# A change to a kernel

A Trainium2 kernel in Tile for eight cores. Each change is traced through the code before it is run; then its result is given, and at the end why.

## The inputs

From the reference program:

~~~python
D_MODEL = 1024
BATCH = 1
SEQ = 1024
DEPTH = 1
H_A = 4
DK_A = 128
DV_A = 128
W_A = H_A * DV_A
CONV_W = 4
CHUNK = 64
H_B = 4
R_KV = 128
DV_B = 128
W_B = H_B * DV_B
H_IDX = 8
D_IDX = 64
TOPK_MAX = 256
Q_BLOCK = 128
N_BUCKETS = 32
MAX_EXACT = 16
MAX_DIST = 128
EPS = 1e-6
SPLITS = (3 * W_A, W_A, H_A, H_A, H_B * R_KV, R_KV, W_B, H_IDX * D_IDX, D_IDX, H_IDX)
SPLIT_OFFSETS = (3072 // 2, 2048, 2052, 2056, 2568, 2696, 3208, 3720, 3784)
D_IN = 3792
kernel_name = 'hybrid_gdn_dsa_parallel_heads'
_drawn_inputs = setup_float32
def setup_float32(seed: int = 0) -> dict:
    key = jax.random.key(0)
    ks = jax.random.split(key, 16)
    nrm = jax.random.normal
    x = nrm(ks[0], (BATCH, SEQ, D_MODEL), jnp.float32)
    c = nrm(ks[1], (BATCH, D_MODEL), jnp.float32)
    w_ada = nrm(ks[2], (DEPTH, D_MODEL, 3 * D_MODEL), jnp.float32) * (0.5 * D_MODEL ** -0.5)
    b_ada = 0.01 * nrm(ks[3], (DEPTH, 3 * D_MODEL), jnp.float32)
    g_pre = 1.0 + 0.05 * nrm(ks[4], (DEPTH, D_MODEL), jnp.float32)
    w_in = nrm(ks[5], (DEPTH, D_MODEL, D_IN), jnp.float32) * (D_MODEL ** -0.5)
    conv_w = nrm(ks[6], (DEPTH, CONV_W, 3 * W_A), jnp.float32) * (CONV_W ** -0.5)
    a_log = jnp.log(jax.random.uniform(ks[7], (DEPTH, H_A), jnp.float32, 1.0, 16.0))
    dt = jnp.exp(jax.random.uniform(ks[8], (DEPTH, H_A), jnp.float32, math.log(1e-3), math.log(1e-1)))
    dt_bias = dt + jnp.log(-jnp.expm1(-dt))
    g_gdn = 1.0 + 0.05 * nrm(ks[9], (DEPTH, DV_A), jnp.float32)
    g_kv = 1.0 + 0.05 * nrm(ks[10], (DEPTH, R_KV), jnp.float32)
    w_uv = nrm(ks[11], (DEPTH, H_B, R_KV, DV_B), jnp.float32) * (R_KV ** -0.5)
    rel_bias = 0.5 * nrm(ks[12], (N_BUCKETS, H_B), jnp.float32)
    w_out = nrm(ks[13], (DEPTH, W_A + W_B, D_MODEL), jnp.float32) * ((W_A + W_B) ** -0.5)
    g_post = 1.0 + 0.05 * nrm(ks[14], (DEPTH, D_MODEL), jnp.float32)
    return {'x': x, 'c': c, 'w_ada': w_ada, 'b_ada': b_ada, 'g_pre': g_pre, 'w_in': w_in,
            'conv_w': conv_w, 'a_log': a_log, 'dt_bias': dt_bias, 'g_gdn': g_gdn, 'g_kv': g_kv,
            'w_uv': w_uv, 'rel_bias': rel_bias, 'w_out': w_out, 'g_post': g_post}
def setup_float32(seed=0):
    import zlib
    import numpy as np
    out = dict(_drawn_inputs(seed))
    spreads = {}
    factors = {'b_ada': 4.551, 'g_gdn': 3.967, 'g_kv': 7.648, 'rel_bias': 4.409, 'g_post': 3.984}
    for name, (base, spread) in spreads.items():
        noise = np.random.default_rng([zlib.crc32(name.encode()), seed]).standard_normal(out[name].shape)
        drawn = base * np.exp(spread * noise) if base else spread * noise
        out[name] = __import__('jax').numpy.asarray(drawn.astype(out[name].dtype))
    for name, factor in factors.items():
        out[name] = (out[name] * factor).astype(out[name].dtype)
    return out
def setup_inputs():
    return {k: jnp.asarray(v).astype(jnp.bfloat16) for k, v in setup_float32(0).items()}
~~~

## The kernel

This version passes the check below.

~~~python
import math
import numpy as np
import ml_dtypes
import concourse.bass as bass
import concourse.tile as tile
from concourse import mybir
from concourse.kernels.custom_comms.mesh import tile_mesh_allgather_device, tile_mesh_alltoall_device
F = mybir.dt.float32
B = mybir.dt.bfloat16
A = mybir.AluOpType
AF = mybir.ActivationFunctionType
X = mybir.AxisListType.X
GROUPS = [list(range(8))]
EPS = 1e-6
NB = 11
BIG = 1.0e30
def input_shard_spec():
    return {
        "w_ada": (None, None, ("core_a", "core_b", "hbm")),
        "b_ada": (None, ("core_a", "core_b", "hbm")),
    }
def _bucket_onehot():
    d = 1023 - np.arange(2048)
    n = np.maximum(d, 0)
    nf = np.maximum(n, 1).astype(np.float32)
    large = 16 + (np.log(nf / np.float32(16)) / np.float32(math.log(128 / 16)) * np.float32(16)).astype(np.int32)
    large = np.minimum(large, 31)
    b = np.where(n < 16, n, large)
    oh = np.zeros((32, 2048), np.float32)
    oh[b, np.arange(2048)] = (d >= 0)
    return oh
def _consts():
    i = np.arange(128)
    r, c = i[:, None], i[None, :]
    ident = (r == c)
    cols = [ident, ident, ident, ident]
    cols.append(r < c)
    cols.append(r <= c)
    cols.append(c < r)
    for b in (1, 2, 4, 8, 16, 32, 64):
        cols.append(((c // (2 * b) == r // (2 * b)) & (c // b % 2 == 1) & (r // b % 2 == 0)) * (-1.0 if b == 1 else 1.0))
    b = 1
    cols.append(((c // (2 * b) == r // (2 * b)) & (r // b % 2 == 1) & (c // b % 2 == 0)) * -1.0)
    cols.append(r + c == 127)
    cols.append(r == c % 64)
    cols.append(r == 64 + c % 64)
    return np.concatenate([m.astype(np.float32) for m in cols], 1)
def kernel(tc, ins, outs):
    nc = tc.nc
    V, S, G, PE, SP = nc.vector, nc.scalar, nc.gpsimd, nc.tensor, nc.sync
    out = outs[0]
    w_in = ins["w_in"][0].rearrange("(k p) c -> p k c", p=128)
    cb_d = nc.inline_tensor(_consts().astype(ml_dtypes.bfloat16), name="cbf")
    oh_d = nc.inline_tensor(_bucket_onehot().astype(ml_dtypes.bfloat16), name="ohot")
    tri_d = nc.inline_tensor((np.arange(128)[:, None] <= np.arange(128)[None, :]).astype(np.float32), name="tri32")
    ca = np.where(np.arange(1920)[None, :] - 896 > np.arange(128)[:, None], -BIG, 0.0)
    ca_d = nc.inline_tensor(ca.astype(ml_dtypes.bfloat16), name="causal")
    cap = np.where(np.arange(1024) < 256, -1e29, 1e30).astype(np.float32)
    flag = (np.arange(1024) >= 128).astype(np.float32)
    cap_d = nc.inline_tensor(np.stack([cap, flag], 1), name="rowcap")
    w = 0.49 * 2.0 ** -np.arange(1, NB + 1)
    i9 = np.concatenate([np.arange(9), np.stack([-w, w], 1).reshape(-1)])
    i9 = np.tile(i9.astype(np.float32)[None, :], (128, 1))
    i9_d = nc.inline_tensor(i9, name="iota9")
    pid = SP.partition_id()
    with (
        tc.sbuf_pool(name="sb", bufs=1) as sb,
        tc.sbuf_pool(name="wk", bufs=2) as wk,
        tc.psum_pool(name="ps", bufs=1) as ps,
        tc.tile_pool(name="dr", bufs=1, space=bass.MemoryType.DRAM) as dr,
        tc.manual_schedule(engines={mybir.EngineType.SP, mybir.EngineType.PE, mybir.EngineType.Activation, mybir.EngineType.DVE, mybir.EngineType.Pool}),
    ):
        def st(shape, dt, name, tag=None):
            return sb.tile(shape, dt, name=name, tag=tag or name)
        def wt(shape, dt, name, bufs=2, tag=None):
            return wk.tile(shape, dt, name=name, tag=tag or name, bufs=bufs)
        def pa(name, shape=(128, 512), dt=F):
            return ps.tile(list(shape), dt, name=name, tag="pa", bufs=2)
        def pb(name, shape=(128, 1024), dt=F):
            return ps.tile(list(shape), dt, name=name, tag="pb", bufs=2)
        def pc(name, shape=(128, 512), dt=F):
            return ps.tile(list(shape), dt, name=name, tag="pc", bufs=2)
        def after(inst, *deps):
            for d in deps:
                tc.add_manual_dep(inst.ins, d.ins.name, mybir.DependencyInfo(mybir.DependencyClass.Sync, mybir.DependencyReason.DATA), reason="load order")
            return inst
        def behind(dep, inst):
            tc.add_manual_dep(inst.ins, dep.ins.name, mybir.DependencyInfo(mybir.DependencyClass.NoSync, mybir.DependencyReason.DATA), reason="issue order")
            return inst
        def mm(o, l, r, start=True, stop=True, **kw):
            return PE.matmul(o, l, r, start=start, stop=stop, **kw)
        def bc(ap, shape):
            return ap.broadcast_to(shape)
        warm = st([128, 1], F, "warm")
        V.memset(warm[:], 0.0)
        S.activation(out=warm[:], in_=warm[:], func=AF.Silu)
        rows = st([64, 128], B, "rows")
        cb = st([128, 18, 128], B, "cb")
        cbv = cb_d[:].rearrange("p (m c) -> p m c", c=128)
        SP.dma_start(out=rows[0:8, :], in_=ins["c"].rearrange("o (k p) -> (o k) p", p=128))
        S.dma_start(out=cb[:, 0, :], in_=cbv[:, 0, :])
        SP.dma_start(out=rows[8:16, :], in_=ins["g_pre"].rearrange("o (k p) -> (o k) p", p=128))
        S.dma_start(out=rows[16:64, :], in_=ins["conv_w"][0].rearrange("j (t p) -> (j t) p", p=128))
        wada = st([128, 8, 384], B, "wada", tag="u6")
        SP.dma_start(out=wada[:], in_=ins["w_ada"][0].rearrange("(k p) c -> p k c", p=128))
        bada = st([1, 384], B, "bada")
        SP.dma_start(out=bada[:], in_=ins["b_ada"][:, :])
        xr = st([128, 1024], B, "xr")
        SP.dma_start(out=xr[:], in_=ins["x"][0][bass.ds(pid * 128, 128), :])
        xh = st([3, 1024], B, "xh")
        hoff = (pid * 128 + 1021) % 1024
        SP.dma_start(out=xh[:], in_=ins["x"][0][bass.ds(hoff, 3), :])
        capt = st([128, 2], F, "capt")
        SP.dma_start(out=capt[:], in_=cap_d[bass.ds(pid * 128, 128), :])
        gkv = st([128, 128], B, "gkv")
        SP.dma_start(out=gkv[:], in_=ins["g_kv"].broadcast_to([128, 128]))
        ohw = st([32, 1152], B, "ohw", tag="smask")
        SP.dma_start(out=ohw[:], in_=oh_d[:, bass.ds(896 - pid * 128, 1152)])
        relb = st([32, 4], B, "relb")
        SP.dma_start(out=relb[:], in_=ins["rel_bias"][:, :])
        ident = cb[:, 0, :]
        MS, MI, ML = cb[:, 4, :], cb[:, 5, :], cb[:, 6, :]
        ones = st([128, 128], B, "ones")
        V.memset(ones[:], 1.0)
        nhalf = st([128, 16], F, "nhalf")
        V.memset(nhalf[:], -0.5)
        hilo1 = st([1, 2], B, "hilo1")
        V.memset(hilo1[:], 0.0)
        V.memset(hilo1[:, 0:1], 1.0)
        pw2 = st([128, NB + 1], F, "pw2")
        for i in range(NB + 1):
            V.memset(pw2[:, i:i + 1], float(2.0 ** -i))
        junk2 = st([128, 128], B, "junk2")
        def rsqrt(o, ms, n):
            G.tensor_tensor(out=o, in0=ms, in1=nhalf[0:ms.shape[0], 0:n], op=A.pow)
        pt = ps.tile([128, 64], B, name="rowsT", tag="pa", bufs=2)
        PE.transpose(pt[:, 0:16], rows[0:16, :], ident[0:16, 0:16])
        cgw = st([128, 64], F, "cgw")
        V.tensor_copy(out=cgw[:, 0:16], in_=pt[:, 0:16])
        cs = st([128, 8], F, "cs")
        S.activation(out=cs[:], in_=cgw[:, 0:8], func=AF.Silu)
        chl = st([128, 8, 2], B, "chl")
        V.tensor_copy(out=chl[:, :, 0], in_=cs[:])
        V.tensor_tensor(out=chl[:, :, 1], in0=cs[:], in1=chl[:, :, 0], op=A.subtract)
        pm = pa("pm")
        for i in range(3):
            for k in range(8):
                mm(pm[:, 2 * i:2 * i + 2], wada[:, k, 128 * i:128 * i + 128], chl[:, k, :], start=(k == 0), stop=False)
            mm(pm[:, 2 * i:2 * i + 2], bada[:, 128 * i:128 * i + 128], hilo1[:], start=False, stop=True)
        mod = st([128, 3], F, "mod")
        i_mod = V.tensor_reduce(out=mod[:], in_=pm[:, 0:6].rearrange("p (i t) -> p i t", t=2), axis=X, op=A.add)
        modall = st([128, 8, 3], F, "modall")
        tile_mesh_allgather_device(tc, modall[:], mod[:], "R p f -> S p R f", replica_groups=GROUPS)
        mflat = modall[:].rearrange("p r i -> p (r i)")
        gsc = st([128, 8], F, "gsc")
        wG = st([128, 8, 1536], B, "wG", tag="wG")
        wR = st([128, 8, 1672], B, "wR", tag="wR")
        wI = st([128, 8, 592], B, "wI", tag="wI")
        wik2 = st([128, 8, 128], B, "wik2")
        junk = st([128, 1024], B, "junk")
        ss = st([128, 1], F, "ss")
        S.activation(out=junk[:], in_=xr[:], func=AF.Square, accum_out=ss[:])
        ssh = st([3, 1], F, "ssh")
        S.activation(out=junk[0:3, :], in_=xh[:], func=AF.Square, accum_out=ssh[:])
        fsb = st([4, 1152], B, "fsb", tag="KC")
        for i in range(3):
            pf = pc("pf")
            mm(pf[0:4, 0:384], relb[:], ohw[:, 384 * i:384 * i + 384], True, True)
            S.copy(out=fsb[:, 384 * i:384 * i + 384], in_=pf[0:4, 0:384])
        V.tensor_scalar(out=ss[:], in0=ss[:], scalar1=1.0 / 1024, scalar2=EPS, op0=A.mult, op1=A.add)
        V.tensor_scalar(out=ssh[:], in0=ssh[:], scalar1=1.0 / 1024, scalar2=EPS, op0=A.mult, op1=A.add)
        rstd = st([128, 1], F, "rstd")
        rsth = st([3, 1], F, "rsth")
        rsqrt(rstd[:], ss[:], 1)
        rsqrt(rsth[:], ssh[:], 1)
        rhi = st([128, 1], B, "rhi")
        V.tensor_copy(out=rhi[:], in_=rstd[:])
        rlo = st([128, 1], F, "rlo")
        V.tensor_tensor(out=rlo[:], in0=rstd[:], in1=rhi[:], op=A.subtract)
        dhi = st([128, 128], B, "dhi")
        dlo = st([128, 128], B, "dlo")
        dh3 = st([3, 4], B, "dh3")
        V.tensor_scalar(out=dhi[:], in0=ident, scalar1=rstd[:], scalar2=None, op0=A.mult)
        i_dlo = V.tensor_scalar(out=dlo[:], in0=ident, scalar1=rlo[:], scalar2=None, op0=A.mult)
        V.tensor_scalar(out=dh3[:], in0=cb[0:3, 0, 0:4], scalar1=rsth[:], scalar2=None, op0=A.mult)
        ptc = ps.tile([128, 64], B, name="convT", tag="pa", bufs=2)
        PE.transpose(ptc[:], rows[:], ident[0:64, 0:64])
        V.tensor_copy(out=cgw[:, 16:64], in_=ptc[:, 16:64])
        diag = st([128, 48, 128], B, "diag", tag="dg12")
        def mkdiag(i):
            e = V if i < 32 else G
            i = 12 * (i % 4) + (i // 4 + 4) % 12
            return e.tensor_scalar(out=diag[:, i, :], in0=ident, scalar1=cgw[:, 16 + i:17 + i], scalar2=None, op0=A.mult)
        for i in range(8):
            mkdiag(i)
        V.scalar_tensor_tensor(out=gsc[:], in0=mflat[:, 8:16], scalar=1.0, in1=cgw[:, 8:16], op0=A.add, op1=A.mult)
        after(SP.dma_start(out=wI[:, :, 512:584], in_=w_in[:, :, 3720:3792]), i_mod)
        SP.dma_start(out=wI[:, :, 584:592], in_=w_in[:, :, 2048:2056])
        tri = st([128, 128], F, "tri")
        SP.dma_start(out=tri[:], in_=tri_d[:, :])
        dtb = st([128, 4], B, "dtb")
        SP.dma_start(out=dtb[:], in_=ins["dt_bias"].broadcast_to([128, 4]))
        alog = st([128, 4], B, "alog")
        SP.dma_start(out=alog[:], in_=ins["a_log"].broadcast_to([128, 4]))
        SP.dma_start(out=wG[:, :, 512:1024], in_=w_in[:, :, 512:1024])
        SP.dma_start(out=wI[:, :, 0:512], in_=w_in[:, :, 3208:3720])
        SP.dma_start(out=cb[:, 1:18, :], in_=cbv[:, 1:18, :])
        hhi = st([128, 8, 132], B, "hhi")
        hlo = st([128, 8, 128], B, "hlo", tag="hlo")
        h32 = st([128, 8, 128], F, "h32", tag="h32")
        px = pb("px")
        for k in range(8):
            o = px[:, k * 128:k * 128 + 128]
            mm(o, xr[:, k * 128:k * 128 + 128], dhi[:], True, False)
            mm(o, xr[:, k * 128:k * 128 + 128], dlo[:], False, True)
        pxh = pc("pxh")
        for k in range(8):
            mm(pxh[:, 4 * k:4 * k + 4], xh[:, k * 128:k * 128 + 128], dh3[:], True, True)
        def hrow(k):
            src = px[:, k * 128:k * 128 + 128]
            if k % 2 == 0:
                V.tensor_scalar(out=h32[:, k, :], in0=src, scalar1=gsc[:, k:k + 1], scalar2=mflat[:, k:k + 1], op0=A.mult, op1=A.add)
            else:
                S.activation(out=h32[:, k, :], in_=src, func=AF.Identity, scale=gsc[:, k:k + 1], bias=mflat[:, k:k + 1])
        def hhl(k):
            S.copy(out=hhi[:, k - 1:k + 1, 4:132], in_=h32[:, k - 1:k + 1, :])
            V.tensor_tensor(out=hlo[:, k - 1:k + 1, :], in0=h32[:, k - 1:k + 1, :], in1=hhi[:, k - 1:k + 1, 4:132], op=A.subtract)
        for k in (0, 1, 2, 3):
            hrow(k)
        hrow(4)
        hhl(1)
        hrow(5)
        hrow(6)
        hhl(3)
        hrow(7)
        hhl(5)
        hhl(7)
        G.tensor_copy(out=wik2[:, :, 0:64], in_=wI[:, :, 512:576])
        i_wik = G.tensor_copy(out=wik2[:, :, 64:128], in_=wI[:, :, 512:576])
        def qdiags():
            for t in range(4):
                G.tensor_tensor(out=diag[:].rearrange("p (j t) c -> p j t c", j=4)[:, :, t, :], in0=bc(ident[:, None, :], [128, 4, 128]), in1=bc(cgw[:, 16:64].rearrange("p (j t) -> p j t", j=4)[:, :, t:t + 1], [128, 4, 128]), op=A.mult)
        hh = st([128, 8, 4], F, "hh")
        V.tensor_tensor(out=hh[:], in0=pxh[:, 0:32].rearrange("p (k t) -> p k t", t=4), in1=bc(gsc[:, :, None], [128, 8, 4]), op=A.mult)
        V.tensor_tensor(out=hh[:], in0=hh[:], in1=bc(mflat[:, 0:8, None], [128, 8, 4]), op=A.add)
        V.memset(hhi[:, :, 0:1], 0.0)
        V.tensor_scalar(out=hhi[:, :, 1:4], in0=hh[:, :, 0:3], scalar1=capt[:, 1:2], scalar2=None, op0=A.mult)
        for i in range(8, 16):
            mkdiag(i)
        S.activation(out=warm[:], in_=warm[:], func=AF.Exp)
        payi = st([128, 128], B, "payi")
        payc = st([128, 256], B, "payc")
        pik = pc("pik")
        piw = pc("piw")
        for k in range(8):
            mm(pik[:, 0:128], wik2[:, k, :], hhi[:, k, 4:132], k == 0, False)
            mm(pik[:, 0:128], wik2[:, k, :], hlo[:, k, :], False, k == 7)
        for k in range(8):
            mm(piw[:, 8:16], hhi[:, k, 4:132], wI[:, k, 584:592], k == 0, k == 7)
        for k in range(8):
            mm(piw[:, 0:8], hhi[:, k, 4:132], wI[:, k, 576:584], k == 0, False)
            mm(piw[:, 0:8], hlo[:, k, :], wI[:, k, 576:584], False, k == 7)
        hiT = st([128, 128], B, "hiT")
        S.copy(out=hiT[:], in_=pik[:, 0:128])
        ba = st([128, 8], F, "ba")
        V.tensor_copy(out=ba[:], in_=piw[:, 8:16])
        V.tensor_copy(out=payi[0:64, :], in_=hiT[0:64, :])
        i_payi = V.tensor_tensor(out=payi[64:128, :], in0=pik[64:128, 0:128], in1=hiT[64:128, :], op=A.subtract)
        after(SP.dma_start(out=wG[:, :, 1024:1536], in_=w_in[:, :, 1024:1536]), i_payi)
        SP.dma_start(out=wG[:, :, 0:512], in_=w_in[:, :, 0:512])
        KI = st([128, 8, 128], B, "KI")
        tile_mesh_allgather_device(tc, KI[:], payi[:], "R p f -> S p R f", replica_groups=GROUPS)
        SP.dma_start(out=wR[:, :, 1032:1160], in_=w_in[:, :, 2568:2696])
        SP.dma_start(out=wR[:, :, 520:1032], in_=w_in[:, :, 2056:2568])
        caus = st([128, 1024], B, "caus")
        SP.dma_start(out=caus[:], in_=ca_d[:, bass.ds(896 - pid * 128, 1024)])
        iota9 = st([128, 9 + 2 * NB], F, "iota9")
        SP.dma_start(out=iota9[:], in_=i9_d[:, :])
        za = st([128, 4], F, "za")
        V.tensor_tensor(out=za[:], in0=ba[:, 4:8], in1=dtb[:], op=A.add)
        zab = st([128, 4], F, "zab")
        V.tensor_reduce(out=zab[:], in_=za[:, :, None], axis=X, op=A.max, apply_absolute_value=True)
        iw = st([128, 8], F, "iw")
        V.tensor_scalar(out=iw[:], in0=piw[:, 0:8], scalar1=float(8 ** -0.5 * 64 ** -0.5), scalar2=None, op0=A.mult)
        for i in range(16, 24):
            mkdiag(i)
        ea = st([128, 4], F, "ea")
        S.activation(out=ea[:], in_=alog[:], func=AF.Exp)
        S.activation(out=zab[:], in_=zab[:], func=AF.Exp, scale=-1.0)
        btan = st([128, 4], F, "btan")
        S.activation(out=btan[:], in_=ba[:, 0:4], func=AF.Exp, scale=-1.0)
        S.activation(out=zab[:], in_=zab[:], func=AF.Ln, bias=1.0)
        S.activation(out=warm[:], in_=warm[:], func=AF.Silu)
        V.scalar_tensor_tensor(out=za[:], in0=za[:], scalar=0.0, in1=zab[:], op0=A.max, op1=A.add)
        gg = st([128, 4], F, "gg")
        V.scalar_tensor_tensor(out=gg[:], in0=za[:], scalar=-1.0, in1=ea[:], op0=A.mult, op1=A.mult)
        beta = st([128, 4], F, "beta")
        V.tensor_scalar(out=btan[:], in0=btan[:], scalar1=1.0, scalar2=None, op0=A.add)
        V.reciprocal(beta[:], btan[:])
        uT = st([128, 12, 132], B, "uT")
        y = st([128, 12, 128], B, "y")
        pus = {}
        def proj(sl):
            if sl % 4 == 0:
                pus[0] = pb("pu")
            tt = (sl + 4) % 12
            o = pus[0][:, 256 * (sl % 4):256 * (sl % 4) + 132]
            for k in range(8):
                mm(o, wG[:, k, 128 * tt:128 * tt + 128], hhi[:, k, :], k == 0, k == 7)
            if sl % 4 == 3:
                (S.copy if sl > 3 else V.tensor_copy)(out=uT[:, sl - 3:sl + 1, :], in_=pus[0][:].rearrange("p (t c) -> p t c", c=256)[:, :, 0:132])
        def conv(sl):
            if sl % 4 == 0:
                pus[1] = pb("pcv")
            for j in range(4):
                mm(pus[1][:, 128 * (sl % 4):128 * (sl % 4) + 128], uT[:, sl, 1 + j:129 + j], diag[:, 12 * j + (sl + 4) % 12, :], j == 0, j == 3)
            if sl % 4 == 3:
                S.activation(out=y[:, sl - 3:sl + 1, :].rearrange("p a b -> p (a b)"), in_=pus[1][:, 0:512], func=AF.Silu)
        iqh = st([128, 512], B, "iqh")
        iql = st([128, 512], B, "iql")
        Q1 = st([128, 2, 2, 256], B, "Q1")
        Q2 = st([128, 2, 2, 256], B, "Q2")
        def rsq2(o, ms):
            G.tensor_scalar(out=o, in0=ms, scalar1=EPS, scalar2=None, op0=A.add)
            rsqrt(o, o, ms.shape[1])
        def iqmm(u):
            piq = pc("piq")
            for t in range(2):
                for k in range(8):
                    w = wI[:, k, 256 * u + 128 * t:256 * u + 128 * t + 128]
                    mm(piq[:, 128 * t:128 * t + 128], w, hhi[:, k, 4:132], k == 0, False)
                    mm(piq[:, 128 * t:128 * t + 128], w, hlo[:, k, :], False, k == 7)
            return piq
        def iqsplit(u, piq):
            S.copy(out=iqh[:, 256 * u:256 * u + 256], in_=piq[:, 0:256])
            V.tensor_tensor(out=iql[:, 256 * u:256 * u + 256], in0=piq[:, 0:256], in1=iqh[:, 256 * u:256 * u + 256], op=A.subtract)
        def iqstack(u):
            sel = pb("sel")
            cs_ = slice(256 * u, 256 * u + 256)
            mm(sel[:, 0:256], cb[:, 16, :], iqh[:, cs_])
            mm(sel[:, 256:512], cb[:, 17, :], iqh[:, cs_])
            mm(sel[:, 512:768], cb[:, 16, :], iql[:, cs_])
            mm(sel[:, 768:1024], cb[:, 17, :], iql[:, cs_])
            S.copy(out=Q1[:, u, :, :].rearrange("p a b -> p (a b)"), in_=sel[:, 0:512])
            V.tensor_copy(out=Q2[:, u, :, :].rearrange("p a b -> p (a b)"), in_=sel[:, 512:1024])
        acct = st([128, 1024], F, "acct", tag="gp")
        def unit(i):
            t, c = i // 2, i % 2
            pp2 = pb("pe")
            tl = slice(128 * (t % 2), 128 * (t % 2) + 128)
            for o in range(2):
                po = pp2[:, 512 * o:512 * o + 512]
                mm(po, Q1[:, t // 2, o, tl], KI[:, 4 * c:4 * c + 4, :], True, False)
                mm(po, Q2[:, t // 2, o, tl], KI[:, 4 * c:4 * c + 4, :], False, True)
            r = wt([128, 1024], F, "relu", 2)
            S.activation(out=r[:], in_=pp2[:], func=AF.Relu)
            a = acct[:, 512 * c:512 * c + 512]
            for o in range(2):
                h = 2 * t + o
                if h == 0:
                    V.tensor_scalar(out=a, in0=r[:, 0:512], scalar1=iw[:, 0:1], scalar2=None, op0=A.mult)
                else:
                    V.scalar_tensor_tensor(out=a, in0=r[:, 512 * o:512 * o + 512], scalar=iw[:, h:h + 1], in1=a, op0=A.mult, op1=A.add)
        for sl in range(4):
            proj(sl)
        for i in range(24, 32):
            mkdiag(i)
        ssq = st([128, 8], F, "ssq")
        rqk = st([128, 8], F, "rqk")
        fac = st([128, 5, 4], F, "fac")
        qkb = st([128, 3, 4, 128], B, "qkb")
        kv = st([128, 4, 256], B, "kv")
        kg = st([128, 4, 128], B, "kg")
        dg = st([128, 4, 128], B, "dg")
        T3 = st([128, 3, 4, 128], B, "T3")
        junk3 = st([128, 128], B, "junk3")
        def norms(y0, c0):
            for i in range(4):
                if i < 2 or y0 == 8:
                    S.activation(out=junk2[:], in_=y[:, y0 + i, :], func=AF.Square, accum_out=ssq[:, c0 + i:c0 + i + 1])
                else:
                    V.tensor_tensor_reduce(out=junk3[:], in0=y[:, y0 + i, :], in1=y[:, y0 + i, :], scale=1.0, scalar=0.0, op0=A.mult, op1=A.add, accum_out=ssq[:, c0 + i:c0 + i + 1])
            rsq2(rqk[:, c0:c0 + 4], ssq[:, c0:c0 + 4])
        def flip(i, e):
            ptt = pa("ptt", (128, 4, 128), B)
            for h in range(4):
                PE.transpose(ptt[:, h, :], qkb[:, i, h, :], ident)
            (S.copy if e == "S" else V.tensor_copy)(out=T3[:, i, :, :], in_=ptt[:])
        iqsplit(0, iqmm(0))
        for sl in range(4):
            conv(sl)
        norms(0, 4)
        pg = pa("pg")
        for h in range(4):
            mm(pg[:, 128 * h:128 * h + 128], bc(gg[:, h:h + 1], [128, 128]), tri[:], True, True)
        pgc = pa("pgc")
        mm(pgc[:, 0:4], tri[:], gg[:], True, True)
        gc = st([128, 8], F, "gc")
        V.tensor_copy(out=gc[:, 0:4], in_=pgc[:, 0:4])
        V.tensor_copy(out=gc[:, 4:8], in_=pg[:].rearrange("p (h j) -> p h j", h=4)[:, :, 127])
        d1 = wt([128, 4, 128], F, "d1", 1, tag="tht")
        V.tensor_tensor(out=d1[:], in0=pg[:].rearrange("p (h j) -> p h j", h=4), in1=bc(gc[:, 0:4, None], [128, 4, 128]), op=A.subtract)
        ngc = st([128, 8], F, "ngc")
        V.tensor_tensor(out=ngc[:, 0:4], in0=gc[:, 4:8], in1=gc[:, 0:4], op=A.subtract)
        iqstack(0)
        egl = st([128, 8], F, "egl")
        S.activation(out=egl[:], in_=gc[:], func=AF.Exp)
        S.activation(out=d1[:], in_=d1[:], func=AF.Abs)
        e1 = st([128, 4, 128], B, "e1")
        S.activation(out=e1[:], in_=d1[:], func=AF.Exp, scale=-1.0)
        ekg = st([128, 4], F, "ekg")
        S.activation(out=ekg[:], in_=ngc[:, 0:4], func=AF.Exp)
        V.tensor_tensor(out=fac[:, 1, :], in0=rqk[:, 4:8], in1=beta[:], op=A.mult)
        for h in range(4):
            V.tensor_scalar(out=qkb[:, 1, h, :], in0=y[:, h, :], scalar1=rqk[:, 4 + h:5 + h], scalar2=None, op0=A.mult)
        for h in range(4):
            V.tensor_scalar(out=qkb[:, 2, h, :], in0=y[:, h, :], scalar1=fac[:, 1, h:h + 1], scalar2=None, op0=A.mult)
        piq1 = iqmm(1)
        flip(1, "S")
        flip(2, "V")
        ghl = st([128, 2, 8], B, "ghl")
        G.tensor_copy(out=ghl[:, 0, :], in_=mflat[:, 16:24])
        G.tensor_tensor(out=ghl[:, 1, :], in0=mflat[:, 16:24], in1=ghl[:, 0, :], op=A.subtract)
        gp = st([128, 1024], F, "gp", tag="h32")
        pgts = []
        iqsplit(1, piq1)
        for g in range(2):
            pgt = pc("pgt")
            pgts.append(pgt)
            for k in range(4):
                for j in range(2):
                    mm(pgt[:, 128 * k:128 * k + 128], bc(ghl[:, j, 4 * g + k:4 * g + k + 1], [128, 128]), ident, j == 0, j == 1)
        EU = st([128, 4, 256], B, "EU")
        EL = st([128, 4, 128], B, "EL")
        EY = st([128, 4, 128], B, "EY")
        E0 = st([128, 4, 128], B, "E0")
        for o_, m_ in ((EL[:], 14), (E0[:], 8), (EY[:], 7)):
            V.tensor_tensor(out=o_, in0=e1[:], in1=bc(cb[:, m_, None, :], [128, 4, 128]), op=A.mult)
        pl = pa("pl")
        for h in range(4):
            mm(pl[:, 128 * h:128 * h + 128], T3[:, 2, h, :], T3[:, 1, h, :])
        pu1 = pa("pu1")
        for h in range(4):
            mm(pu1[:, 128 * h:128 * h + 128], T3[:, 1, h, :], T3[:, 2, h, :])
        Tms, Yms = [], []
        UA = st([128, 4, 256], B, "UA")
        Um = st([128, 6, 4, 128], B, "Um", tag="u6")
        T4, Y4 = qkb[:, 2, :, :], qkb[:, 1, :, :]
        fourh = lambda t: t[:].rearrange("p (h c) -> p h c", h=4)
        idb = bc(ident[:, None, :], [128, 4, 128])
        V.tensor_tensor(out=T4, in0=fourh(pl), in1=EL[:], op=A.mult)
        V.tensor_tensor(out=Um[:, 0, :, :], in0=fourh(pu1), in1=E0[:], op=A.mult)
        V.tensor_tensor(out=T4, in0=T4, in1=idb, op=A.add)
        V.tensor_tensor(out=Y4, in0=fourh(pu1), in1=EY[:], op=A.mult)
        V.tensor_tensor(out=EU[:, :, 0:128], in0=e1[:], in1=bc(cb[:, 4, None, :], [128, 4, 128]), op=A.mult)
        V.tensor_tensor(out=Y4, in0=Y4, in1=idb, op=A.add)
        Tms, Yms = [T4[:, 0:2, :], T4[:, 2:4, :]], [Y4[:, 0:2, :], Y4[:, 2:4, :]]
        iqstack(1)
        for g in range(2):
            S.copy(out=gp[:, 512 * g:512 * g + 512], in_=pgts[g][:])
        unit(0)
        unit(1)
        V.tensor_tensor(out=UA[:, :, 0:128], in0=pu1[:].rearrange("p (h c) -> p h c", h=4), in1=EU[:, :, 0:128], op=A.mult)
        V.tensor_tensor(out=fac[:, 2, :], in0=fac[:, 1, :], in1=egl[:, 0:4], op=A.mult)
        V.tensor_tensor(out=fac[:, 3, :], in0=rqk[:, 4:8], in1=ekg[:], op=A.mult)
        for lv in range(1, 6):
            (V if lv < 3 else G).tensor_tensor(out=Um[:, lv, :, :], in0=UA[:, :, 0:128], in1=bc(cb[:, 8 + lv, None, :], [128, 4, 128]), op=A.mult)
        dgl = st([128, 4, 128], B, "dgl")
        def gscale(o, i_, f):
            G.tensor_tensor(out=o, in0=i_, in1=bc(f[:, :, None], [128, 4, 128]), op=A.mult)
        gscale(dgl[:], idb, egl[:, 4:8])
        gscale(dg[:], idb, egl[:, 0:4])
        qdiags()
        G.tensor_tensor(out=EU[:, :, 128:256], in0=e1[:], in1=bc(MI[:, None, :], [128, 4, 128]), op=A.mult)
        KC = st([128, 8, 256], B, "KC")
        bias = st([128, 4, 1024], B, "bias")
        fdr = dr.tile([4, 1152], B, name="fdr")
        fap = fdr[:]
        ckss = st([128, 1], F, "ckss")
        ckr = st([128, 1], F, "ckr")
        ckraw = st([128, 128], F, "ckraw")
        def ckv1():
            pck = pb("pck")
            for k in range(8):
                mm(pck[:, 0:128], hhi[:, k, 4:132], wR[:, k, 1032:1160], k == 0, k == 7)
            S.activation(out=junk2[:], in_=pck[:, 0:128], func=AF.Square, scale=float(128 ** -0.5), accum_out=ckss[:])
            S.copy(out=ckraw[:], in_=pck[:, 0:128])
            rsq2(ckr[:], ckss[:])
        def ckv2():
            V.scalar_tensor_tensor(out=payc[:, 0:128], in0=ckraw[:], scalar=ckr[:], in1=gkv[:], op0=A.mult, op1=A.mult)
            pct = ps.tile([128, 128], B, name="pct", tag="pb", bufs=2)
            PE.transpose(pct[:], payc[:, 0:128], ident)
            S.copy(out=payc[:, 128:256], in_=pct[:])
            tile_mesh_allgather_device(tc, KC[:], payc[:], "R p f -> S p R f", replica_groups=GROUPS)
        def moreloads():
            SP.dma_start(out=fdr[:], in_=fsb[:])
            SP.dma_start(out=bias[:], in_=bass.AP(fap.tensor, fap.offset, [[1, 128], [1152, 4], [1, 1024]]))
            SP.dma_start(out=wR[:, :, 0:512], in_=w_in[:, :, 1536:2048])
            SP.dma_start(out=wR[:, :, 1160:1672], in_=w_in[:, :, 2696:3208])
            SP.dma_start(out=ggdn[:], in_=ins["g_gdn"].broadcast_to([128, 128]))
            SP.dma_start(out=gpost[:], in_=ins["g_post"].broadcast_to([128, 1024]))
            SP.dma_start(out=wuv[:], in_=ins["w_uv"][0].rearrange("h r d -> r h d"))
        ggdn = st([128, 128], B, "ggdn")
        gpost = st([128, 1024], B, "gpost")
        wuv = st([128, 4, 128], B, "wuv")
        qbT = st([128, 512], B, "qbT")
        pqs = {}
        def qb(t):
            if t == 0:
                pqs[0] = pb("pqb")
            for k in range(8):
                mm(pqs[0][:, 128 * t:128 * t + 128], wR[:, k, 520 + 128 * t:648 + 128 * t], hhi[:, k, 4:132], k == 0, k == 7)
            if t == 3:
                S.mul(out=qbT[:], in_=pqs[0][:, 0:512], mul=float(128 ** -0.5))
        zA = st([128, 4, 128], F, "za_")
        zB = st([128, 4, 128], F, "zb_")
        def zproj(j, part):
            c0 = (0, 1160)[j]
            if part == 0:
                pqs[1] = (pb, pa)[j]("pz", (128, 512))
            o = pqs[1][:]
            for k in range(2 * part, 2 * part + 2):
                mm(o, hhi[:, k, 4:132], wR[:, k, c0:c0 + 512], k == 0, k == 7)
        def qprep1():
            for h in range(4):
                S.activation(out=qkb[:, 0, h, :], in_=y[:, 8 + h, :], func=AF.Copy, scale=fac[:, 0, h:h + 1])
        def qprep2():
            ptt = pa("ptt", (128, 4, 128), B)
            for h in range(4):
                PE.transpose(ptt[:, h, :], qkb[:, 0, h, :], ident)
            S.copy(out=T3[:, 0, :, :], in_=ptt[:])
        def attn():
            pua = pa("pua")
            for h in range(4):
                mm(pua[:, 128 * h:128 * h + 128], T3[:, 1, h, :], T3[:, 0, h, :])
            S.copy(out=qkb[:, 1, :, :], in_=pua[:].rearrange("p (h c) -> p h c", h=4))
            G.tensor_tensor(out=UA[:, :, 128:256], in0=qkb[:, 1, :, :], in1=EU[:, :, 128:256], op=A.mult)
        def kvprep():
            gscale(kv[:, :, 128:256], y[:, 4:8, :], beta[:])
        def dgprep():
            gscale(kg[:], y[:, 0:4, :], fac[:, 3, :])
            gscale(kv[:, :, 0:128], y[:, 0:4, :], fac[:, 2, :])
        wout = st([128, 8, 1024], B, "wout", tag="wG")
        wov = ins["w_out"][0].rearrange("(k p) c -> p k c", p=128)
        R = st([128, 4], F, "R")
        rec = st([128, 1], F, "rec")
        sbf = st([128, 1024], B, "sbf", tag="sbf")
        sshf = st([128, 1024], F, "sshf", tag="sshf")
        jmt = st([128, 2, 1024], F, "jmt", tag="wI")
        cnt = st([128, 1], F, "cnt")
        smask = st([128, 1024], B, "smask", tag="smask")
        mids = [0.0]
        def rowmax():
            for c in range(2):
                V.tensor_reduce(out=R[:, c:c + 1], in_=acct[:, 512 * c:512 * c + 512], axis=X, op=A.max, apply_absolute_value=True)
            V.tensor_tensor(out=R[:, 2:3], in0=R[:, 0:1], in1=R[:, 1:2], op=A.max)
            V.tensor_scalar(out=R[:, 3:4], in0=R[:, 2:3], scalar1=1e-30, scalar2=1.0 / 0.49, op0=A.max, op1=A.mult)
            V.reciprocal(rec[:], R[:, 3:4])
            V.scalar_tensor_tensor(out=sbf[:], in0=acct[:], scalar=rec[:], in1=caus[:], op0=A.mult, op1=A.add)
        def shift():
            G.tensor_tensor(out=sshf[:], in0=acct[:], in1=bc(R[:, 2:3], [128, 1024]), op=A.add)
            G.tensor_tensor(out=sshf[:], in0=sshf[:], in1=caus[:], op=A.add)
        def bisect(i):
            mid = mids[0]
            V.tensor_scalar(out=junk[:], in0=sbf[:], scalar1=mid if i == 0 else mid[:], scalar2=-256.5, op0=A.is_ge, op1=A.add, accum_out=cnt[:])
            st_ = iota9[:, 9 + 2 * i:11 + 2 * i]
            if i < NB - 1:
                if i > 0:
                    ab = wt([128, 2], F, "ab")
                    V.tensor_tensor(out=ab[:], in0=bc(mid[:], [128, 2]), in1=st_, op=A.add)
                else:
                    ab = st_
                lo_, hi_ = ab[:, 0:1], ab[:, 1:2]
            else:
                ab = wt([128, 2], F, "ab")
                V.tensor_tensor(out=ab[:, 1:2], in0=mid[:], in1=iota9[:, 9 + 2 * i - 1:10 + 2 * i - 1], op=A.add)
                lo_, hi_ = mid[:], ab[:, 1:2]
            m2 = wt([128, 1], F, "mid")
            V.tensor_scalar(out=m2[:], in0=cnt[:], scalar1=lo_, scalar2=hi_, op0=A.max, op1=A.min)
            mids[0] = m2
        def topfinish():
            hi = mids[0]
            V.tensor_scalar(out=junk[:], in0=sbf[:], scalar1=hi[:], scalar2=0.0, op0=A.is_ge, op1=A.add, accum_out=cnt[:])
            top = st([128, 9], F, "top")
            cand = st([128, 1024], F, "cand", tag="gp")
            V.scalar_tensor_tensor(out=cand[:], in0=sbf[:], scalar=hi[:], in1=sshf[:], op0=A.is_lt, op1=A.mult)
            V.max(out=top[:, 1:9], in_=cand[:])
            V.tensor_scalar(out=top[:, 0:1], in0=top[:, 1:2], scalar1=float(1.0 + 2.0 ** -23), scalar2=None, op0=A.mult)
            m = st([128, 1], F, "m")
            V.tensor_scalar(out=m[:], in0=cnt[:], scalar1=-1.0, scalar2=256.0, op0=A.mult, op1=A.add)
            V.tensor_scalar(out=m[:], in0=m[:], scalar1=8.0, scalar2=0.0, op0=A.min, op1=A.max)
            thr = st([128, 1], F, "thr")
            sel9 = st([128, 9], F, "sel9")
            V.scalar_tensor_tensor(out=sel9[:], in0=iota9[:, 0:9], scalar=m[:], in1=top[:], op0=A.is_equal, op1=A.mult, accum_out=thr[:])
            V.tensor_scalar(out=thr[:], in0=thr[:], scalar1=capt[:, 0:1], scalar2=-1e29, op0=A.min, op1=A.max)
            V.tensor_scalar(out=smask[:], in0=sshf[:], scalar1=thr[:], scalar2=-BIG, op0=A.is_lt, op1=A.mult)
        L = lambda f, *a: (lambda: f(*a))
        fills = [
            [L(moreloads), L(unit, 2), L(unit, 3)], [L(unit, 4)],
            [L(unit, 5)], [L(unit, 6), L(ckv1)],
            [L(unit, 7)], [L(proj, 4), L(proj, 5)],
            [L(proj, 6), L(proj, 7)], [L(rowmax), L(conv, 4), L(conv, 5), L(conv, 6), L(conv, 7), L(dgprep), L(shift)],
            [L(bisect, 0), L(kvprep), L(qb, 0)], [L(ckv2), L(qb, 1)],
            [L(bisect, 1), L(qb, 2)], [],
        ]
        pend = [None, None]
        for lv in range(6):
            for g in range(2):
                pp = (pa, pc)[g]("pp", (128, 256))
                for h in range(2):
                    mm(pp[:, 128 * h:128 * h + 128], Um[:, lv, 2 * g + h, :], Tms[g][:, h, :])
                Pm = wt([128, 2, 128], B, "Pm", 4)
                S.mul(out=Pm[:].rearrange("p a b -> p (a b)"), in_=pp[:], mul=-1.0)
                pend[g] = Pm
            for f in fills[2 * lv]:
                f()
            for g in range(2):
                pk = (pa, pc)[g]
                Tm, Ym, Pm = Tms[g], Yms[g], pend[g]
                if lv < 5:
                    T2 = wt([128, 2, 128], B, "Tm", 4)
                    pt2 = pk("pt2", (128, 256))
                    for h in range(2):
                        o = pt2[:, 128 * h:128 * h + 128]
                        mm(o, ident, Tm[:, h, :], True, False)
                        mm(o, Ym[:, h, :], Pm[:, h, :], False, True)
                    S.copy(out=T2[:].rearrange("p a b -> p (a b)"), in_=pt2[:])
                    Tms[g] = T2
                Y2 = wt([128, 2, 128], B, "Ym", 4)
                py = pk("py", (128, 256))
                for h in range(2):
                    o = py[:, 128 * h:128 * h + 128]
                    mm(o, ident, Ym[:, h, :], True, False)
                    mm(o, Pm[:, h, :], Ym[:, h, :], False, True)
                S.copy(out=Y2[:].rearrange("p a b -> p (a b)"), in_=py[:])
                Yms[g] = Y2
            for f in fills[2 * lv + 1]:
                f()
        wn = st([128, 4, 128], B, "wn")
        uu = st([128, 4, 128], B, "uu")
        for g in range(2):
            pw = pa("pw")
            for hh_ in range(2):
                mm(pw[:, 256 * hh_:256 * hh_ + 256], Yms[g][:, hh_, :], kv[:, 2 * g + hh_, :])
            pv = pw[:].rearrange("p (h c) -> p h c", h=2)
            S.mul(out=wn[:, 2 * g:2 * g + 2, :], in_=pv[:, :, 0:128], mul=-1.0)
            S.copy(out=uu[:, 2 * g:2 * g + 2, :], in_=pv[:, :, 128:256])
        qb(3)
        bisect(2)
        bisect(3)
        sA = st([128, 8, 192], B, "sA")
        pMt = pa("pMt")
        for h in range(4):
            o = pMt[:, 128 * h:128 * h + 128]
            mm(o, ident, dgl[:, h, :], True, False)
            mm(o, wn[:, h, :], kg[:, h, :], False, True)
        pB = pa("pB")
        for h in range(4):
            mm(pB[:, 128 * h:128 * h + 128], kg[:, h, :], uu[:, h, :])
        sA2 = sA[:].rearrange("p (h t) c -> p h t c", t=2)
        S.copy(out=sA2[:, :, :, 0:128], in_=bc(pMt[:].rearrange("p (h c) -> p h c", h=4)[:, :, None, :], [128, 4, 2, 128]))
        S.copy(out=sA[:, :, 128:192], in_=pB[:].rearrange("p (d c) -> p d c", d=8))
        rA = st([128, 8, 192], B, "rA")
        tile_mesh_alltoall_device(tc, rA[:], sA[:], replica_groups=GROUPS)
        G.tensor_tensor(out=gp[:], in0=gp[:], in1=gpost[:], op=A.mult)
        for sl in range(8, 12):
            proj(sl)
        sS = st([128, 8, 64], B, "sS")
        V.memset(sS[:, 0, :], 0.0)
        bisect(4)
        i_sc = S.copy(out=sS[:, 1, :], in_=rA[:, 0, 128:192])
        after(SP.dma_start(out=wout[:, 0:4, :], in_=wov[:, 0:4, :]), i_sc)
        for n in range(1, 7):
            pS = pc("pS")
            mm(pS[:, 0:64], ident, rA[:, n, 128:192], True, False)
            mm(pS[:, 0:64], rA[:, n, 0:128], sS[:, n, :], False, True)
            S.copy(out=sS[:, n + 1, :], in_=pS[:, 0:64])
            if n < 5:
                conv(n + 7)
                zproj(0, n - 1)
        rS = st([128, 8, 64], B, "rS")
        tile_mesh_alltoall_device(tc, rS[:], sS[:], replica_groups=GROUPS)
        norms(8, 0)
        S.activation(out=zA[:].rearrange("p a b -> p (a b)"), in_=pqs[1][:], func=AF.Silu)
        G.tensor_scalar(out=fac[:, 0, :], in0=rqk[:, 0:4], scalar1=float(128 ** -0.5), scalar2=None, op0=A.mult)
        G.tensor_tensor(out=zA[:], in0=zA[:], in1=bc(ggdn[:, None, :], [128, 4, 128]), op=A.mult)
        for i in range(4):
            zproj(1, i)
        S.activation(out=zB[:].rearrange("p a b -> p (a b)"), in_=pqs[1][:], func=AF.Silu)
        S.activation(out=warm[:], in_=warm[:], func=AF.Exp)
        for i in range(5, NB):
            bisect(i)
        topfinish()
        rmx = st([128, 4], F, "rmx")
        nrm = st([128, 4], F, "nrm")
        rsm = st([128, 4], F, "rsm")
        rin = st([128, 4], F, "rin")
        ob = st([128, 8, 128], B, "ob")
        oT = st([128, 512], B, "oT")
        oTT = st([128, 8, 128], B, "oTT")
        lgs = {}
        PTs = wt([128, 2, 8, 128], B, "PTs", 2, tag="relu")
        PX = [wt([128, 2, 1024], B, "PX0", 2, tag="relu"), st([128, 2, 1024], B, "PX1", tag="gp")]
        def logits(h):
            lg = lgs[h] = pb("lg")
            for c in range(2):
                o = lg[:, 512 * c:512 * c + 512]
                mm(o, qbT[:, 128 * h:128 * h + 128], KC[:, 4 * c:4 * c + 4, 128:256], True, False)
                mm(o, cb[:, 15, :], bias[:, h, 512 * c:512 * c + 512], False, True)
        def rowmx(h):
            jm = jmt[:, h % 2, :]
            V.tensor_tensor_reduce(out=jm, in0=lgs[h][:], in1=smask[:], scale=1.0, scalar=-BIG, op0=A.add, op1=A.max, accum_out=rmx[:, h:h + 1])
            V.tensor_scalar(out=nrm[:, h:h + 1], in0=rmx[:, h:h + 1], scalar1=-1.0, scalar2=None, op0=A.mult)
        def softmax(h):
            jm = jmt[:, h % 2, :]
            S.activation(out=PX[h // 2][:, h % 2, :], in_=jm, func=AF.Exp, bias=nrm[:, h:h + 1], accum_out=rsm[:, h:h + 1])
        def flipP(h):
            P, PT = PX[h // 2][:, h % 2, :], PTs[:, h % 2, :, :]
            ptp = pc("ptp", (128, 8, 128), B)
            for n in range(8):
                PE.transpose(ptp[:, n, :], P[:, 128 * n:128 * n + 128], ident)
            V.tensor_copy(out=PT[:, 0:4, :], in_=ptp[:, 0:4, :])
            S.copy(out=PT[:, 4:8, :], in_=ptp[:, 4:8, :])
        def av(h):
            PT = PTs[:, h % 2, :, :]
            po2 = pa("po2", (128, 256))
            for n in range(8):
                mm(po2[:, 0:128], KC[:, n, 0:128], PT[:, n, :], n == 0, n == 7)
            S.copy(out=oT[:, 128 * h:128 * h + 128], in_=po2[:, 0:128])
            V.reciprocal(rin[:, h:h + 1], rsm[:, h:h + 1])
            mm(po2[:, 128:256], oT[:, 128 * h:128 * h + 128], wuv[:, h, :])
            V.scalar_tensor_tensor(out=ob[:, 4 + h, :], in0=po2[:, 128:256], scalar=rin[:, h:h + 1], in1=zB[:, h, :], op0=A.mult, op1=A.mult)
        def delta():
            po_ = pc("po_")
            for h in range(4):
                o = po_[:, 128 * h:128 * h + 128]
                mm(o, UA[:, h, 128:256], uu[:, h, :], True, False)
                i_po = mm(o, QT[:, h, :], rS[:, 2 * h:2 * h + 2, :], False, True)
            after(SP.dma_start(out=wout[:, 4:8, :], in_=wov[:, 4:8, :]), i_po)
            for h in range(4):
                S.activation(out=junk2[:], in_=po_[:, 128 * h:128 * h + 128], func=AF.Square, scale=float(128 ** -0.5), accum_out=oss[:, h:h + 1])
            rsq2(ors[:], oss[:])
            lgs["o"] = po_
        def delta2():
            po_ = lgs["o"]
            for h in range(4):
                V.scalar_tensor_tensor(out=ob[:, h, :], in0=po_[:, 128 * h:128 * h + 128], scalar=ors[:, h:h + 1], in1=zA[:, h, :], op0=A.mult, op1=A.mult)
        def flipO(g):
            ptt = pc("ptt2", (128, 4, 128), B)
            for h in range(4):
                PE.transpose(ptt[:, h, :], ob[:, 4 * g + h, :], ident)
            (S.copy if g else V.tensor_copy)(out=oTT[:, 4 * g:4 * g + 4, :], in_=ptt[:])
        oss = st([128, 4], F, "oss")
        ors = st([128, 4], F, "ors")
        logits(0)
        logits(1)
        qprep1()
        qprep2()
        rowmx(0)
        softmax(0)
        rowmx(1)
        logits(2)
        attn()
        softmax(1)
        rowmx(2)
        logits(3)
        pq = pc("pq")
        for h in range(4):
            o = pq[:, 128 * h:128 * h + 128]
            mm(o, qkb[:, 0, h, :], dg[:, h, :], True, False)
            mm(o, wn[:, h, :], UA[:, h, 128:256], False, True)
        QT = st([128, 4, 128], B, "QT")
        S.copy(out=QT[:].rearrange("p a b -> p (a b)"), in_=pq[:])
        softmax(2)
        rowmx(3)
        flipP(0)
        softmax(3)
        delta()
        av(0)
        flipP(1)
        av(1)
        delta2()
        flipP(2)
        flipO(0)
        av(2)
        flipP(3)
        pmb = pb("pmx")
        pmx = [pmb[:, 0:512], pmb[:, 512:1024]]
        for c in range(2):
            for k in range(4):
                mm(pmx[c], oTT[:, k, :], wout[:, k, 512 * c:512 * c + 512], k == 0, False)
        av(3)
        flipO(1)
        for c in range(2):
            for k in range(4, 8):
                mm(pmx[c], oTT[:, k, :], wout[:, k, 512 * c:512 * c + 512], False, k == 7)
        mss = st([128, 4], F, "mss")
        mg = st([128, 1024], F, "mg", tag="sshf")
        for c in range(2):
            S.activation(out=junk[:, 0:512], in_=pmx[c], func=AF.Square, accum_out=mss[:, c:c + 1])
            V.tensor_tensor(out=mg[:, 512 * c:512 * c + 512], in0=pmx[c], in1=gp[:, 512 * c:512 * c + 512], op=A.mult)
        V.tensor_tensor(out=mss[:, 2:3], in0=mss[:, 0:1], in1=mss[:, 1:2], op=A.add)
        V.tensor_scalar(out=mss[:, 3:4], in0=mss[:, 2:3], scalar1=1.0 / 1024, scalar2=EPS, op0=A.mult, op1=A.add)
        mrs = st([128, 1], F, "mrs")
        rsqrt(mrs[:], mss[:, 3:4], 1)
        ov = out[0].rearrange("(r p) d -> p r d", p=128)
        for c in range(2):
            fb = st([128, 512], B, "fb%d" % c)
            V.scalar_tensor_tensor(out=fb[:], in0=mg[:, 512 * c:512 * c + 512], scalar=mrs[:], in1=xr[:, 512 * c:512 * c + 512], op0=A.mult, op1=A.add)
            fall = st([128, 8, 512], B, "fall%d" % c, tag=("dg12" if c == 0 else "wI"))
            tile_mesh_allgather_device(tc, fall[:], fb[:], "R p f -> S p R f", replica_groups=GROUPS, stream=c)
            (S if c else SP).dma_start(out=ov[:, :, 512 * c:512 * c + 512], in_=fall[:])
~~~

## The check

Each version is built for the chip and then run in the instruction-level simulator with its race detector on. The run must end, and the outputs must be finite and agree with the reference within bounds. A version can fail by a data race, a semaphore race, a deadlock, NaN or inf, wrong values, a read of memory that it has not written, or a refusal by the build. The simulator fills memory that was never written with NaN and refuses most reads of bytes that still belong to an earlier tile. Tile gives a tile its slot at its first write; tiles of one tag take their slots in the order in which the code first writes them, while other ready work may be reordered; a deadlock over slots is found when the kernel is built.

## Change 1, to the kernel above

~~~diff
--- before.py
+++ after.py
@@ -4,6 +4,7 @@
 import concourse.bass as bass
 import concourse.tile as tile
 from concourse import mybir
+from concourse.replica_groups import get_cc_xor_peer_info
 from concourse.kernels.custom_comms.mesh import tile_mesh_allgather_device, tile_mesh_alltoall_device
 F = mybir.dt.float32
 B = mybir.dt.bfloat16
@@ -804,9 +805,19 @@
         mrs = st([128, 1], F, "mrs")
         rsqrt(mrs[:], mss[:, 3:4], 1)
         ov = out[0].rearrange("(r p) d -> p r d", p=128)
+        fbs = [st([128, 512], B, "fb%d" % c) for c in range(2)]
+        falls = [st([128, 8, 512], B, "fall%d" % c, tag=("dg12" if c == 0 else "wI")) for c in range(2)]
         for c in range(2):
-            fb = st([128, 512], B, "fb%d" % c)
-            V.scalar_tensor_tensor(out=fb[:], in0=mg[:, 512 * c:512 * c + 512], scalar=mrs[:], in1=xr[:, 512 * c:512 * c + 512], op0=A.mult, op1=A.add)
-            fall = st([128, 8, 512], B, "fall%d" % c, tag=("dg12" if c == 0 else "wI"))
-            tile_mesh_allgather_device(tc, fall[:], fb[:], "R p f -> S p R f", replica_groups=GROUPS, stream=c)
-            (S if c else SP).dma_start(out=ov[:, :, 512 * c:512 * c + 512], in_=fall[:])
+            V.scalar_tensor_tensor(out=fbs[c][:], in0=mg[:, 512 * c:512 * c + 512], scalar=mrs[:], in1=xr[:, 512 * c:512 * c + 512], op0=A.mult, op1=A.add)
+        with tc.collective(replica_groups=GROUPS, shared_outs=[f[:] for f in falls], sems=2) as cc:
+            for arm in tc.SwitchCoreId([mybir.EngineType.Pool], n=128):
+                r = arm.logical % 8
+                to = get_cc_xor_peer_info(arm.logical, r, node_id_4=arm.node_id_4)
+                for c in range(2):
+                    cc.remote_dma(falls[c][:, r, :], fbs[c][:], remote_sem=cc.sems[c], pid=to.peer_pid, routing_id=to.peer_routing_id, dma_engine_mask=to.peer_dma_mask)
+                if r == 0:
+                    total = sum(get_cc_xor_peer_info(arm.logical + q, q, node_id_4=arm.node_id_4).peer_dma_mask.bit_count() for q in range(8))
+                    for c in range(2):
+                        cc.wait_inc(cc.sems[c], total, acquire=[falls[c][:]])
+        for c in range(2):
+            (S if c else SP).dma_start(out=ov[:, :, 512 * c:512 * c + 512], in_=falls[c][:])
~~~

### Trace

1. The diff, in order.
   - Import hunk: adds `get_cc_xor_peer_info`.
   - Tail, allocation: `fb0`/`fb1` ([128,512] bf16) and `fall0`/`fall1` ([128,8,512] bf16, tags `dg12` and `wI`) are now allocated in lists before the loop.
   - Tail, compute: both `V.scalar_tensor_tensor` run first, into `fbs[0]` and `fbs[1]`.
   - Tail, exchange: the two `tile_mesh_allgather_device` calls go. In their place is one `tc.collective` with two semaphores and both `falls` as `shared_outs`, with a 128-arm switch on Pool.
   - Tail, store: `(S if c else SP).dma_start(out=ov[...], in_=falls[c][:])` moves to a loop after the collective.

2. Space. `fall0` takes 8·512·2 = 8192 bytes per partition, in the slot of `diag` at 48·128·2 = 12288. `fall1` takes 8192, in `wI` with 8·592·2 = 9472 for `wI` and 2·1024·4 = 8192 for `jmt`. Shapes and tags match the earlier ones, and `fb0`/`fb1` keep their names and sizes. No growth arises.

3. Does allocating `fall1` early displace a live `jmt`? A slot is given at first write, and the last user of `jmt` is `softmax(3)`, which precedes this code. `diag` is last read by `conv(11)`, also earlier. On the local core the slots can be released before the collective.

4. Vector operands. `fbs[c]` gets `mg[:, 512c:512c+512]` times `mrs` plus `xr[:, 512c:512c+512]`. All are [128,512] in SBUF with a [128,1] fp32 scalar, exactly as in the removed lines. Both halves are written before any remote send reads them. This is legal.

5. Which cores send where? In the arm for `arm.logical` = L, `r = arm.logical % 8`, and the peer comes from `get_cc_xor_peer_info(arm.logical, r, ...)`. By its name the peer is L xor r.
   - L=0: r=0, peer 0.
   - L=1: r=1, peer 1^1 = 0.
   - L=5: r=5, peer 5^5 = 0.
   - L=7: r=7, peer 7^7 = 0.
   - L=13 on another chip: r=5, peer 8, the first core of that chip.

   Each core runs only its own arm, and that arm has no loop over peers. So each core issues one remote DMA per half, always to rank 0 of its group.

6. What arrives at rank 0? Core r writes `falls[c][:, r, :]`, so slots 0 to 7 are filled by cores 0 to 7, each [128,512] from `fbs[c]`. Source and destination shapes agree, and the eight destinations are disjoint. With `ov = out[0].rearrange("(r p) d -> p r d", p=128)`, slot r is rows 128r to 128r+127, which is core r's shard of `x`. Rank 0 assembles the right tensor.

7. Does the wait on rank 0 count correctly? `total` sums, for q = 0 to 7, the bit count of the mask for `get_cc_xor_peer_info(arm.logical + q, q)`. With r = 0, that is sender base+q and xor q, the same argument pairs that the senders use. If each send raises the remote semaphore once per engine in its mask, the sum equals all eight sends. Each half has its own semaphore, so half 1 cannot fill half 0's count. The helper's body is not printed, so one increment per mask bit is taken from the matching arguments only. The Trainium skill's DMA page says that participating engines finish independently and that only the full count means the data has landed; waiting for the whole sum respects that.

8. Can a sender write into rank 0's slot while rank 0 still uses the earlier tile there? `shared_outs=[f[:] for f in falls]` hands both destinations to the collective. Its readiness handshake is inside the builder and not printed. No printed line shows a missing edge, so no finding rests here.

9. Could the switch stall? Ranks 1 to 7 only send in their arms and, as far as `cc.wait_inc` goes, wait for nothing. Rank 0 sends to itself, then waits for increments that every other arm issues without conditions. There is no cycle: the senders' inputs do not depend on rank 0's wait. The two sends of an arm read different tiles.

10. Who writes `falls` on ranks 1 to 7? The removed `tile_mesh_allgather_device(tc, fall[:], fb[:], ...)` filled all eight slots on every core. In the new code the only writes are the `cc.remote_dma` destinations, and step 5 sends every one of them to rank 0. Not even the core's own shard is placed locally: on L=3, `fbs[c]` goes to core 0 slot 3, and core 3's own `falls[c][:, 3, :]` receives nothing. So on ranks 1 to 7 all 8192 bytes per partition of both tiles are unwritten under that name.

11. Are those bytes read there? The final loop stands outside the switch and outside `if r == 0`. Every core runs `dma_start(out=ov[:, :, 512 * c:512 * c + 512], in_=falls[c][:])`. On core 1, the `fall0` read covers bytes last written as `diag` (`dg12`), and `fall1` covers bytes last written as `jmt` or `wI`. The checker refuses most reads of bytes that still belong to an earlier tile. `shared_outs` declares an output but puts no data on those cores.

12. Might the read be harmless because only rank 0's output is compared? The printed code does not show which cores' `out` is compared. The arms' asymmetry suggests a deliberate gather to one core. Even then the stores on the other seven cores still read tiles that no core fills. If the simulator let the read through, their outputs would hold old `diag` and `jmt` bit patterns in place of the result.

13. Is there a race on ranks 1 to 7? They have no `wait_inc`, but no remote write targets them either, so nothing is unordered with their stores. The removed waits matter only through the absent data.

14. Weighing. The sends, count and layout on rank 0 look consistent, and no stall or space refusal is visible. The fault met first is the store's read of `falls` on ranks 1 to 7, which holds on every schedule. Wrong values on those cores come second. What remains uncertain is whether cores other than rank 0 are checked for such reads. The forecast is a failure by a read of bytes still belonging to an earlier tile.

Verdict before the run: it reads memory that it has not written, or goes out of bounds (chance of passing: 30 in 100).

### Result

The version read memory that it had not written, or went out of bounds.

~~~text
concourse.bass_interp.WorkerFailure: Worker process crashed during simulation: 2 (exit code 1), 3 (exit code 1), 4 (exit code 1), 5 (exit code 1), 6 (exit code 1), 7 (exit code 1), 8 (exit code 1)
Worker 2 raised RuntimeError: Attempt to read data for sbuf tensor fall0_1570 (id: 207) accessed memory that's potentially conflicting with
- diag_241 (line 75, id: 43)
(The other workers' errors are in this exception's `raised`, and on stderr.)
~~~

## Why change 1 failed

Another version passed the same check. Against the failing version:

~~~diff
--- before.py
+++ after.py
@@ -795,6 +795,9 @@
         for c in range(2):
             for k in range(4, 8):
                 mm(pmx[c], oTT[:, k, :], wout[:, k, 512 * c:512 * c + 512], False, k == 7)
+        falls = [st([128, 8, 512], B, "fall%d" % c, tag=("dg12" if c == 0 else "wI")) for c in range(2)]
+        for c in range(2):
+            G.memset(falls[c][:], 0.0)
         mss = st([128, 4], F, "mss")
         mg = st([128, 1024], F, "mg", tag="sshf")
         for c in range(2):
@@ -806,7 +809,6 @@
         rsqrt(mrs[:], mss[:, 3:4], 1)
         ov = out[0].rearrange("(r p) d -> p r d", p=128)
         fbs = [st([128, 512], B, "fb%d" % c) for c in range(2)]
-        falls = [st([128, 8, 512], B, "fall%d" % c, tag=("dg12" if c == 0 else "wI")) for c in range(2)]
         for c in range(2):
             V.scalar_tensor_tensor(out=fbs[c][:], in0=mg[:, 512 * c:512 * c + 512], scalar=mrs[:], in1=xr[:, 512 * c:512 * c + 512], op0=A.mult, op1=A.add)
         with tc.collective(replica_groups=GROUPS, shared_outs=[f[:] for f in falls], sems=2) as cc:
~~~

The message names `fall0` on worker 2 and says the read meets bytes of `diag`. Each arm of the switch sends once per half, `cc.remote_dma(falls[c][:, r, :], fbs[c][:], ...)`, and the peer arguments `arm.logical, r` with r = logical % 8 point to rank 0. Rank 0 so receives eight slots, 8·512·2 = 8192 bytes per partition per half. Ranks 1 to 7 receive none, and no line writes their own shard into `falls`. The stores stand after the switch and run on every core: `dma_start(out=ov[...], in_=falls[c][:])`. On seven cores they read tiles never written; `fall0`, the one in the message, is in the `dg12` slot last held by `diag`. Seven workers, 2 to 8, crashed, which fits the seven ranks. The rule, that most reads of bytes still owned by an earlier tile are refused, comes from the check and the message.

Previously `tile_mesh_allgather_device` filled `fall` on every core.

The repair's `G.memset(falls[c][:], 0.0)`, with the allocation moved up to it, gives both tiles a local first write. It silences the check: the peers still get no data and store zeros. Since that version passed, their outputs are likely not compared. By the code, a chip running the failing version would store stale bits to `out` on ranks 1 to 7 and correct rows on rank 0; not run.

On a chip. Only the checker objects to this; by the code and the pages no harm to the result on a chip follows (not run).

The trace in hindsight. The forecast was right. Steps 10 and 11 decided it: no line writes `falls` on ranks 1 to 7, yet every core's store reads it. Step 9 is false in "Rank 0 sends to itself, then waits for increments": `cc.wait_inc` by default only declares the count and holds no engine; rank 0's later stores of `falls` wait for it. Its "wait for nothing" for ranks 1 to 7 is false too: a store after the join waits for the largest count that any arm announces, and the join pads up the arms that announced less, so those stores go ahead with no data behind them. Its conclusion of no stall stands. Steps 5 and 7 rested on the unprinted helper, the first on the name's xor, the second on one increment per mask bit; step 8 left the handshake open. The result settles step 12's doubt about refusal: the read is refused on seven workers. The second fault, absent data on ranks 1 to 7, remains in the passing version as zeros and was not flagged.

To carry over. When an all-gather is replaced by sends to one rank, check on every other rank who writes the destination tile before any read of it that stands outside the rank's own arm.
